# A change to a kernel

A Trainium2 kernel in Tile for eight cores. Each change is traced through the code before it is run; then its result is given, and at the end why.

## The inputs

From the reference program:

~~~python
D_MODEL = 2048
BATCH = 1
SEQ = 256
DEPTH = 2
N_MIXERS = 2
BLOCK = 128
NEG_INF = -1e30
RMS_EPS = 1e-6
FOX_HEAD_DIM = 64
FOX_HEADS = D_MODEL // FOX_HEAD_DIM
FOX_WIDTH = FOX_HEADS * FOX_HEAD_DIM
FOX_IN = 4 * FOX_WIDTH + FOX_HEADS
SWA_HEAD_DIM = 64
SWA_Q_HEADS = D_MODEL // SWA_HEAD_DIM
SWA_KV_HEADS = SWA_Q_HEADS // 8
SWA_GROUP = SWA_Q_HEADS // SWA_KV_HEADS
SWA_WINDOW = 128
SWA_WIDTH = SWA_Q_HEADS * SWA_HEAD_DIM
SWA_KV_WIDTH = SWA_KV_HEADS * SWA_HEAD_DIM
SWA_IN = 2 * SWA_WIDTH + 2 * SWA_KV_WIDTH
ROPE_THETA = 500000.0
ROT_DIM = SWA_HEAD_DIM // 4
N_FOX_LAYERS = (DEPTH + 1) // 2
N_SWA_LAYERS = DEPTH // 2
kernel_name = "fox_swa_sink_interleaved_gated_hybrid"
_drawn_inputs = setup_float32
def setup_float32(seed: int = 0) -> dict:
    key = jax.random.key(0)
    ks = jax.random.split(key, 10)
    x = jax.random.normal(ks[0], (BATCH, SEQ, D_MODEL), jnp.float32)
    norm_g = 1.0 + 0.02 * jax.random.normal(ks[1], (DEPTH, D_MODEL), jnp.float32)
    fox_w_in = jax.random.normal(ks[2], (N_FOX_LAYERS, D_MODEL, FOX_IN), jnp.float32) * D_MODEL ** -0.5
    fox_b_f = (jnp.linspace(1.0, 6.0, FOX_HEADS, dtype=jnp.float32)[None, :]
               + 0.1 * jax.random.normal(ks[3], (N_FOX_LAYERS, FOX_HEADS), jnp.float32))
    fox_w_out = jax.random.normal(ks[4], (N_FOX_LAYERS, FOX_WIDTH, D_MODEL), jnp.float32) * FOX_WIDTH ** -0.5
    swa_w_in = jax.random.normal(ks[5], (N_SWA_LAYERS, D_MODEL, SWA_IN), jnp.float32) * D_MODEL ** -0.5
    swa_sinks = 0.5 * jax.random.normal(ks[6], (N_SWA_LAYERS, SWA_Q_HEADS), jnp.float32)
    swa_w_out = jax.random.normal(ks[7], (N_SWA_LAYERS, SWA_WIDTH, D_MODEL), jnp.float32) * SWA_WIDTH ** -0.5
    final_g = 1.0 + 0.02 * jax.random.normal(ks[8], (D_MODEL,), jnp.float32)
    return {"x": x, "norm_g": norm_g, "fox_w_in": fox_w_in, "fox_b_f": fox_b_f,
            "fox_w_out": fox_w_out, "swa_w_in": swa_w_in, "swa_sinks": swa_sinks,
            "swa_w_out": swa_w_out, "final_g": final_g}
def setup_float32(seed=0):
    import zlib
    import numpy as np
    out = dict(_drawn_inputs(seed))
    spreads = {}
    factors = {'norm_g': 6.62, 'swa_sinks': 60.662, 'final_g': 8.166}
    for name, (base, spread) in spreads.items():
        noise = np.random.default_rng([zlib.crc32(name.encode()), seed]).standard_normal(out[name].shape)
        drawn = base * np.exp(spread * noise) if base else spread * noise
        out[name] = __import__('jax').numpy.asarray(drawn.astype(out[name].dtype))
    for name, factor in factors.items():
        out[name] = (out[name] * factor).astype(out[name].dtype)
    return out
def setup_inputs():
    return {k: jnp.asarray(v).astype(jnp.bfloat16) for k, v in setup_float32(0).items()}
~~~

## The kernel

This version passes the check below.

~~~python
import numpy as np
import ml_dtypes
from concourse import mybir, bass
import concourse.tile as tile
BF = mybir.dt.bfloat16
F16 = mybir.dt.float16
F32 = mybir.dt.float32
AF = mybir.ActivationFunctionType
ALU = mybir.AluOpType
AX = mybir.AxisListType
NEG = -1e30
EPS = 1e-6
ALL8 = ("core_a", "core_b", "hbm")
def input_shard_spec():
    return {
        "fox_w_out": (None, None, ALL8),
        "swa_w_out": (None, None, ALL8),
        "final_g": (ALL8,),
        "x": (None, None, ALL8),
        "norm_g": (None, ALL8),
        "fox_b_f": (None, ALL8),
        "swa_sinks": (None, ALL8),
    }
def _consts():
    p = np.arange(128)
    mask_c = np.where(p[None, :] <= p[:, None], 0.0, NEG)
    mask_w = np.where(p[None, :] > p[:, None], 0.0, NEG)
    sel = np.zeros((128, 4))
    for h in range(4):
        for base in (0, 64, 96):
            sel[base + h, h] = -1.0
    tri = (p[:, None] <= p[None, :]).astype(np.float32)
    cb = np.concatenate([mask_c, mask_w, tri, sel], 1).astype(ml_dtypes.bfloat16)
    inv = 500000.0 ** (-np.arange(8, dtype=np.float32) / 8)
    cos = np.zeros((128, 2, 16), np.float32)
    sin = np.zeros((128, 2, 16), np.float32)
    for b in range(2):
        ang = (p + 128 * b).astype(np.float32)[:, None] * inv[None, :].astype(np.float32)
        cos[:, b] = np.concatenate([np.cos(ang), np.cos(ang)], 1)
        sin[:, b] = np.concatenate([-np.sin(ang), np.sin(ang)], 1)
    cf = np.concatenate([cos.reshape(128, 32), sin.reshape(128, 32)], 1).astype(np.float32)
    unit = np.concatenate([np.ones((128, 32)), np.zeros((128, 32))], 1)
    return cb, cf, np.concatenate([cf, unit], 0).astype(np.float32)
def kernel(tc, ins, outs):
    nc = tc.nc
    x_d = ins["x"][0]
    wi1, wi2 = ins["fox_w_in"][0], ins["swa_w_in"][0]
    wo1_d, wo2_d = ins["fox_w_out"][0], ins["swa_w_out"][0]
    out_d = outs[0][0]
    pid = nc.partition_id()
    cb_np, cf_np, cu_np = _consts()
    cb_d = nc.inline_tensor(cb_np, name="cb_tab")
    cf_d = nc.inline_tensor(cf_np, name="cf_tab")
    cu_d = nc.inline_tensor(cu_np, name="cu_tab")
    id_d = nc.inline_tensor(np.eye(128).astype(ml_dtypes.bfloat16), name="id_tab")
    DVE, ACT, POOL, PE = nc.vector, nc.scalar, nc.gpsimd, nc.tensor
    SYNC = mybir.DependencyInfo(mybir.DependencyClass.Sync, mybir.DependencyReason.DATA)
    from contextlib import ExitStack
    with ExitStack() as es:
        P = es.enter_context(tc.sbuf_pool(name="sb", bufs=1))
        PS = es.enter_context(tc.psum_pool(name="ps", bufs=8))
        def sb(shape, dt, name):
            return P.tile(shape, dt, name=name)
        def ps(shape, dt, name):
            return PS.tile(shape, dt, name=name, tag="bank")
        SY, SC = nc.sync, nc.scalar
        es.enter_context(tc.manual_schedule(engines=None))
        x_o = sb([128, 2, 256], BF, "x_o")
        ident = sb([128, 128], BF, "ident")
        gc = sb([128, 4], BF, "gc")
        wfo = sb([128, 2, 32], BF, "wfo")
        bf_b = sb([128, 4], BF, "bf_b")
        cb = sb([128, 388], BF, "cb")
        cf, cu = sb([128, 64], F32, "cf"), sb([128, 64], F32, "cu")
        sk_b = sb([128, 4], BF, "sk_b")
        gf_b = sb([128, 256], BF, "gf_b")
        SY.dma_start(out=x_o[:], in_=x_d.rearrange("(b p) c -> p b c", p=128))
        SC.dma_start(out=ident[:], in_=id_d[:, :])
        SC.dma_start(out=gc[:, 0:2], in_=ins["norm_g"][0].rearrange("(m p) -> p m", p=128))
        SC.dma_start(out=wfo[:], in_=wi1[bass.ds(pid * 256, 256), 8192:8224].rearrange("(m p) c -> p m c", p=128))
        SC.dma_start(out=bf_b[:], in_=ins["fox_b_f"][0].partition_broadcast(128))
        SC.dma_start(out=gc[:, 2:4], in_=ins["norm_g"][1].rearrange("(m p) -> p m", p=128))
        SC.dma_start(out=sk_b[:], in_=ins["swa_sinks"][0].partition_broadcast(128))
        ACT.preload_act_table_set("natural_log_exp_and_others")
        wqk = sb([128, 2, 8, 2, 256], BF, "wqk")
        wv = sb([128, 2, 8, 256], BF, "wv")
        wg = sb([128, 2, 8, 256], BF, "wg")
        wo1 = sb([128, 2, 8, 256], BF, "wo1")
        w2 = sb([128, 2, 8, 320], BF, "w2")
        w2g = sb([128, 2, 8, 256], BF, "w2g")
        wo2 = sb([128, 2, 8, 256], BF, "wo2")
        def rows(w):
            return w.rearrange("(r m p) c -> p m r c", p=128, m=2)
        wq_v = rows(wi1[:, bass.ds(pid * 256, 256)])
        wk_v = rows(wi1[:, bass.ds(pid * 256 + 2048, 256)])
        wv_v = rows(wi1[:, bass.ds(pid * 256 + 4096, 256)])
        wg_v = rows(wi1[:, bass.ds(pid * 256 + 6144, 256)])
        kvh = pid // 2
        q2_v = rows(wi2[:, bass.ds(pid * 256, 256)])
        odd = pid % 2
        u2_v = rows(wi2[:, bass.ds(kvh * 64 + odd * 256 + 2048, 64)])
        g2_v = rows(wi2[:, bass.ds(pid * 256 + 2560, 256)])
        wo1_v, wo2_v = rows(wo1_d), rows(wo2_d)
        quarters = [(m, slice(4 * j, 4 * j + 4)) for m in range(2) for j in range(2)]
        queue = []
        def load(out, in_, behind=None):
            d = SY.dma_start(out=out, in_=in_)
            queue.append(d)
            if behind is None and len(queue) > 4:
                behind = queue[-5]
            if behind is not None:
                tc.add_manual_dep(d.ins, behind.ins.name, SYNC)
        m, s = quarters[0]
        load(wqk[:, m, s, 0, :], wq_v[:, m, s, :])
        load(wqk[:, m, s, 1, :], wk_v[:, m, s, :])
        wz = sb([128, 256], BF, "wz")
        DVE.memset(wz[:], 0.0)
        mask_c, mask_w, tri_b = (cb[:, i * 128:(i + 1) * 128] for i in range(3))
        cosA, sinA = sb([128, 2, 5, 16], F32, "cosA"), sb([128, 2, 5, 16], F32, "sinA")
        mask2 = mask_c.unsqueeze(1).to_broadcast([128, 2, 128])
        mc4 = sb([128, 4, 129], BF, "mc4")
        mw4 = sb([128, 4, 128], BF, "mw4")
        kP = sb([128, 4, 256], F16, "kP")
        vP = sb([128, 2, 4, 128], F16, "vP")
        CT = sb([128, 2, 128], BF, "CT")
        CB = sb([128, 256], BF, "CB")
        k2P = sb([128, 2, 256], F16, "k2P")
        v2P = [sb([128, 4, 64], F16, f"v2P{b}") for b in range(2)]
        mhalf = sb([128, 2], F32, "mhalf")
        ones_b = sb([128, 1], BF, "ones_b")
        ones_w = sb([128, 128], BF, "ones_w")
        ch = sb([128, 128], F16, "ch")
        cmul = sb([128, 2], F32, "cmul")
        cadd = sb([128, 2], F32, "cadd")
        DVE.memset(kP[:], 0.0)
        DVE.memset(vP[:], 0.0)
        DVE.memset(mhalf[:], -0.5)
        DVE.memset(ones_w[:], 1.0)
        DVE.memset(CT[:], 0.0)
        yall1 = [[sb([128, 8, 128], F16, f"yall1_{b}{m}") for m in range(2)] for b in range(2)]
        xall = [[sb([128, 8, 128], F16, f"xall_{b}{m}") for m in range(2)] for b in range(2)]
        yall2 = [[sb([128, 8, 128], F16, f"yall2_{b}{m}") for m in range(2)] for b in range(2)]
        pall = [sb([128, 8, 1], F32, f"pall_{b}") for b in range(2)]
        fall = [[sb([128, 8, 256], BF, "fall_0")], [sb([128, 8, 128], BF, f"fall_1{n}") for n in range(2)]]
        sall = [sb([128, 8, 1 + b], F32, f"sall_{b}") for b in range(2)]
        xT = [sb([128, 8, 256], F16, f"xT_{m}") for m in range(2)]
        fxa = sb([128, 8, 10], F32, "fxa")
        uall = [sb([128, 8, 64], F16, f"uall_{b}") for b in range(2)]
        dests = [*uall, *xT, fxa, *yall1[0], *yall1[1], *xall[0], *xall[1], *pall, *yall2[0], *yall2[1], *fall[0], *fall[1], *sall]
        cc = es.enter_context(tc.collective(replica_groups=[list(range(8))], shared_outs=[d[:] for d in dests], sems=len(dests)))
        sem_of = {id(d): cc.sems[i] for i, d in enumerate(dests)}
        def gather(dst, src, **pattern):
            s = sem_of[id(dst)]
            inc = cc.remote_dma_broadcast_einops(dst[:], src, remote_sem=s, **(pattern or {"repeat": "R p f -> S p R f"}))
            cc.wait_inc(s, inc, acquire=[dst[:]])
        def row_diags(r, n, name):
            hi, lo = sb([128, n], BF, name + "_hi"), sb([128, n], F32, name + "_lo")
            dg = sb([128, n, 2, 128], BF, name + "_dg")
            DVE.tensor_copy(hi[:], r)
            DVE.tensor_tensor(out=lo[:], in0=r, in1=hi[:], op=ALU.subtract)
            hf = sb([128, n], F32, name + "_hf")
            DVE.tensor_copy(hf[:], hi[:])
            for b in range(n):
                for i, c in enumerate((hf, lo)):
                    DVE.tensor_scalar(out=dg[:, b, i, :], in0=ident[:], scalar1=c[:, b:b + 1], scalar2=None, op0=ALU.mult)
            return dg
        def row_mm(dst, dg):
            n = dg.shape[1]
            for b in range(n):
                for i in range(2):
                    PE.matmul(dst[:, b * 128:(b + 1) * 128], lhsT=ones_w[:], rhs=dg[:, b, i, :], start=(b == 0 and i == 0), stop=(b == n - 1 and i == 1))
        warm_ps = ps([128, 256], F32, "warm_ps")
        def warm(n):
            for _ in range(n):
                PE.matmul(warm_ps[:], lhsT=wz[:, 0:128], rhs=wz[:], start=True, stop=True)
        POOL.memset(ones_b[:], 1.0)
        POOL.memset(cmul[:, 0:1], 1.0 / 2048)
        POOL.memset(cmul[:, 1:2], 64.0 / 2048)
        POOL.memset(cadd[:, 0:1], EPS)
        POOL.memset(cadd[:, 1:2], 64.0 * EPS)
        warm(10)
        gT = sb([128, 4], F32, "gT")
        DVE.tensor_copy(gT[:, 0:2], gc[:, 0:2])
        xTo = sb([128, 2, 256], F16, "xTo")
        for m in range(2):
            pt = ps([128, 256], BF, "xtp")
            for b in range(2):
                PE.transpose(pt[:, b * 128:(b + 1) * 128], x_o[:, b, m * 128:(m + 1) * 128], ident[:])
            x_done = DVE.tensor_scalar(out=xTo[:, m, :], in0=pt[:], scalar1=gT[:, m:m + 1], scalar2=None, op0=ALU.mult)
            if m == 0:
                gather(xT[m], xTo[:, m, :])
        warm(9)
        fps = ps([128, 2, 32], F32, "fps")
        for b in range(2):
            for m in range(2):
                PE.matmul(fps[:, b, :], lhsT=xTo[:, m, b * 128:(b + 1) * 128], rhs=wfo[:, m, :], start=m == 0, stop=m == 1)
        fmsg = sb([128, 8, 2, 5], F32, "fmsg")
        ssq = sb([128, 2], F32, "ssq")
        sqj = [sb([128, 256], F32, f"sqj{b}") for b in range(2)]
        ACT.activation(out=sqj[0][:], in_=x_o[:, 0, :], func=AF.Square, accum_out=ssq[:, 0:1])
        DVE.scalar_tensor_tensor(out=sqj[1][:], in0=x_o[:, 1, :], scalar=1.0, in1=x_o[:, 1, :], op0=ALU.mult, op1=ALU.mult, accum_out=ssq[:, 1:2])
        DVE.tensor_copy(fmsg[:, :, :, 4], ssq[:].unsqueeze(1).to_broadcast([128, 8, 2]))
        DVE.tensor_copy(fmsg[:, :, :, 0:4], fps[:].rearrange("p b (s h) -> p s b h", s=8))
        gather(fxa, fmsg[:].rearrange("p s b c -> p s (b c)"), rearrange="R P S F -> S P R F")
        gather(xT[1], xTo[:, 1, :])
        POOL.tensor_copy(ch[:], ident[:])
        m, s = quarters[1]
        load(wqk[:, m, s, 0, :], wq_v[:, m, s, :], x_done)
        load(wqk[:, m, s, 1, :], wk_v[:, m, s, :])
        for m, s in quarters[2:]:
            load(wqk[:, m, s, 0, :], wq_v[:, m, s, :])
            load(wqk[:, m, s, 1, :], wk_v[:, m, s, :])
        SY.dma_start(out=cb[:], in_=cb_d[:, :])
        for w_t, view in ((wv, wv_v), (wg, wg_v), (wo1, wo1_v)):
            for m, s in quarters:
                load(w_t[:, m, s, :], view[:, m, s, :])
        def load_w2(m, behind=None):
            for j in range(2):
                load(w2[:, m, 4 * j:4 * j + 4, 0:256], q2_v[:, m, 4 * j:4 * j + 4, :], behind)
            load(w2[:, m, :, 256:320], u2_v[:, m, :, :], behind)
        load_w2(0)
        SY.dma_start(out=cf[:], in_=cf_d[:, :])
        SY.dma_start(out=cu[:], in_=cu_d[bass.ds(odd * 128, 128), :])
        xg_done = []
        warm(4)
        qps = ps([128, 2, 256], F32, "qps")
        kps = ps([128, 2, 256], F32, "kps")
        def qk_proj(m, rs, between=None):
            for qk, dst in ((0, qps), (1, kps)):
                if qk == 1 and between is not None:
                    between()
                for r in rs:
                    for c in range(2):
                        PE.matmul(dst[:, c, :], lhsT=wqk[:, m, r, qk, c * 128:(c + 1) * 128], rhs=xT[m][:, r, :],
                                  start=(m == 0 and r == 0 and c == 0), stop=(m == 1 and r == 7 and c == 1))
        qk_proj(0, range(4))
        qk_proj(0, range(4, 8))
        fx = sb([128, 2, 5], F32, "fx")
        DVE.tensor_reduce(out=fx[:].rearrange("p b c -> p (b c)"), in_=fxa[:].rearrange("p r c -> p c r"), axis=AX.X, op=ALU.add)
        ms = sb([128, 2], F32, "ms")
        rstd = sb([128, 2], F32, "rstd")
        DVE.tensor_scalar(out=ms[:], in0=fx[:, :, 4], scalar1=1.0 / 2048, scalar2=EPS, op0=ALU.mult, op1=ALU.add)
        POOL.tensor_tensor(out=rstd[:], in0=ms[:], in1=mhalf[:], op=ALU.pow)
        POOL.tensor_copy(mc4[:, :, 0:128], mask_c.unsqueeze(1).to_broadcast([128, 4, 128]))
        POOL.tensor_copy(mc4[:, :, 128], sk_b[:])
        POOL.tensor_copy(mw4[:, :, 1:128], mask_w[:, 1:128].unsqueeze(1).to_broadcast([128, 4, 127]))
        POOL.tensor_copy(mw4[:, :, 0], sk_b[:])
        z = sb([128, 2, 4], F32, "z")
        for b in range(2):
            DVE.scalar_tensor_tensor(out=z[:, b, :], in0=fx[:, b, 0:4], scalar=rstd[:, b:b + 1], in1=bf_b[:], op0=ALU.mult, op1=ALU.add)
        az = sb([128, 2, 4], F32, "az")
        DVE.scalar_tensor_tensor(out=az[:], in0=z[:], scalar=-1.0, in1=z[:], op0=ALU.mult, op1=ALU.min)
        ez = sb([128, 2, 4], F32, "ez")
        ACT.activation(out=ez[:], in_=az[:], func=AF.Exp)
        lz = sb([128, 2, 4], F32, "lz")
        ACT.activation(out=lz[:], in_=ez[:], func=AF.Ln, bias=1.0)
        ACT.preload_act_table_set("exp_and_others")
        dg1 = row_diags(rstd[:], 2, "r1")
        qk_proj(1, range(4))
        rps = ps([128, 256], F32, "rps")
        row_mm(rps, dg1)
        LF = sb([128, 2, 3, 4], BF, "LF")
        lf, lr = sb([128, 2, 4], F32, "lf"), sb([128, 2, 4], F32, "lr")
        DVE.scalar_tensor_tensor(out=lf[:], in0=z[:], scalar=0.0, in1=lz[:], op0=ALU.min, op1=ALU.subtract)
        DVE.tensor_copy(LF[:, :, 0, :], lf[:])
        DVE.tensor_tensor(out=lr[:], in0=lf[:], in1=LF[:, :, 0, :], op=ALU.subtract)
        DVE.tensor_copy(LF[:, :, 1, :], lr[:])
        DVE.tensor_tensor(out=LF[:, :, 2, :], in0=lr[:], in1=LF[:, :, 1, :], op=ALU.subtract)
        rbc = sb([128, 256], F32, "rbc")
        ACT.activation(out=rbc[:], in_=rps[:], func=AF.Copy)
        lfb = [LF[:, b].rearrange("p i h -> p (i h)") for b in range(2)]
        cps = ps([128, 2, 12], F32, "cps")
        def sum_mm():
            PE.matmul(cps[:, 0, :], lhsT=tri_b, rhs=lfb[0], start=True, stop=False)
            PE.matmul(cps[:, 1, :], lhsT=ones_w[:], rhs=lfb[0], start=False, stop=False)
            PE.matmul(cps[:, 1, :], lhsT=tri_b, rhs=lfb[1], start=False, stop=True)
        qk_proj(1, range(4, 8), sum_mm)
        qT = sb([128, 2, 256], F16, "qT")
        def q_out(c):
            DVE.scalar_tensor_tensor(out=qT[:, c, :], in0=qps[:, c, :], scalar=0.125, in1=rbc[:], op0=ALU.mult, op1=ALU.mult)
        def k_out(c):
            for e in range(2):
                r = slice(e * 64, e * 64 + 64)
                DVE.tensor_tensor(out=kP[r, 2 * c + e, :], in0=kps[r, c, :], in1=rbc[r], op=ALU.mult)
        vps = [ps([128, 256], F32, f"vps{b}") for b in range(2)]
        def v_proj(m, rs):
            for r in rs:
                for b in range(2):
                    PE.matmul(vps[b][:], lhsT=xT[m][:, r, b * 128:(b + 1) * 128], rhs=wv[:, m, r, :],
                              start=(m == 0 and r == 0), stop=(m == 1 and r == 7))
        def v_out(b):
            src = vps[b][:].rearrange("p (r e d) -> p r e d", r=2, e=2)
            for e in range(2):
                ACT.activation(out=vP[:, b, e::2, e * 64:e * 64 + 64], in_=src[:, :, e, :], func=AF.Copy, scale=rstd[:, b:b + 1])
        class Gate:
            def __init__(self, name):
                self.h, self.t, self.g = (sb([128, 128], F32, name + n) for n in "htg")
            def mm(self, w, b, c, xs, between=None):
                self.gp = ps([128, 128], F32, "gp")
                for m in range(2):
                    if m == 1 and between is not None:
                        between()
                    for r in range(8):
                        PE.matmul(self.gp[:], lhsT=w[:, m, r, c * 128:(c + 1) * 128], rhs=xs(m, r), start=(m == 0 and r == 0), stop=(m == 1 and r == 7))
                return self
            def half(self, r_row):
                DVE.scalar_tensor_tensor(out=self.h[:], in0=self.gp[:], scalar=0.5, in1=r_row, op0=ALU.mult, op1=ALU.mult)
                ACT.activation(out=self.t[:], in_=self.h[:], func=AF.Tanh)
                return self
            def out(self, eng=DVE):
                if eng is DVE:
                    DVE.scalar_tensor_tensor(out=self.g[:], in0=self.t[:], scalar=1.0, in1=self.h[:], op0=ALU.add, op1=ALU.mult)
                else:
                    POOL.tensor_tensor(out=self.g[:], in0=self.t[:], in1=self.h[:], op=ALU.mult)
                    POOL.tensor_tensor(out=self.g[:], in0=self.g[:], in1=self.h[:], op=ALU.add)
        def gate1(b, c):
            return Gate(f"g1_{b}{c}").mm(wg, b, c, lambda m, r: xT[m][:, r, b * 128:(b + 1) * 128]).half(rbc[:, b * 128:(b + 1) * 128])
        class Pair:
            def __init__(self, b, c, lay):
                self.b, self.c, self.lay, self.h0 = b, c, lay, 2 * c
                self.name = f"a{lay}_{b}{c}"
                self.nk = 128 * (b + 1) + (1 if lay == 2 and b == 0 else 0)
                self.k0 = 1 if lay == 2 and b == 1 else 0
                self.n = 128 * (b + 1)
                self.e = sb([128, 2, self.nk], F16, self.name + "_e")
                self.p = sb([128, 2, self.n], F16, self.name + "_p") if lay == 2 else self.e
                self.ngm, self.sums, self.rc = (sb([128, 2], F32, self.name + n) for n in ("_ngm", "_sum", "_rc"))
                if self.k0:
                    POOL.memset(self.p[:, :, 0:1], 0.0)
            def mm(self):
                b, h0 = self.b, self.h0
                sp = self.sp = ps([128, 2, self.nk], F32, "sp")
                if self.lay == 1:
                    for i in range(2):
                        PE.matmul(sp[:, i, :], lhsT=cb[:, 384 + h0 + i:385 + h0 + i].to_broadcast([128, 128]), rhs=CB[:, 0:self.n], start=i == 0, stop=False)
                    PE.matmul(sp[:, :, b * 128:], lhsT=ident[:], rhs=mask2, start=False, stop=False)
                    for i in range(2):
                        PE.matmul(sp[:, i, :], lhsT=qT[:, self.c, b * 128:(b + 1) * 128], rhs=kP[:, h0 + i, 0:self.n], start=False, stop=i == 1)
                    return
                if b == 0:
                    PE.matmul(sp[:], lhsT=ident[:], rhs=mc4[:, h0:h0 + 2, :], start=True, stop=False)
                else:
                    PE.matmul(sp[:, :, 0:128], lhsT=ident[:], rhs=mw4[:, h0:h0 + 2, :], start=True, stop=False)
                    PE.matmul(sp[:, :, 128:256], lhsT=ident[:], rhs=mask2, start=False, stop=False)
                for i in range(2):
                    PE.matmul(sp[:, i, self.k0:self.n], lhsT=q2T[b][:, self.c, :], rhs=k2P[:, i, self.k0:self.n], start=False, stop=i == 1)
            def red(self):
                DVE.tensor_reduce(out=self.ngm[:], in_=self.sp[:], axis=AX.X, op=ALU.max, negate=True)
            def exp(self):
                for i in range(2):
                    ACT.activation(out=self.e[:, i, :], in_=self.sp[:, i, :], func=AF.Exp, bias=self.ngm[:, i:i + 1], accum_out=self.sums[:, i:i + 1])
            def norm(self):
                DVE.reciprocal(self.rc[:], self.sums[:])
                for i in range(2):
                    DVE.tensor_scalar(out=self.p[:, i, self.k0:self.n], in0=self.e[:, i, self.k0:self.n], scalar1=self.rc[:, i:i + 1], scalar2=None, op0=ALU.mult)
            def tr(self, on_act):
                nb = self.b + 1
                self.pT = sb([128, 2, nb, 128], F16, self.name + "_pT")
                tp = ps([128, 2, nb, 128], F16, "tp")
                for i in range(2):
                    for kb in range(nb):
                        PE.transpose(tp[:, i, kb, :], self.p[:, i, kb * 128:(kb + 1) * 128], ch[:])
                if on_act:
                    ACT.activation(out=self.pT[:], in_=tp[:], func=AF.Copy)
                else:
                    DVE.tensor_copy(self.pT[:], tp[:])
            def values(self):
                self.yp = ps([128, 128], F32, "yp")
                for i in range(2):
                    for kb in range(self.b + 1):
                        v = vP[:, kb, self.h0 + i, :] if self.lay == 1 else v2P[kb][:].rearrange("p (e a) d -> p e (a d)", e=2)[:, i, :]
                        PE.matmul(self.yp[:], lhsT=v, rhs=self.pT[:, i, kb, :], start=(i == 0 and kb == 0), stop=(i == 1 and kb == self.b))
            def send(self, gate, dst):
                ys = sb([128, 128], F16, self.name + "_ys")
                self.done = DVE.tensor_tensor(out=ys[:], in0=self.yp[:], in1=gate.g[:], op=ALU.mult)
                gather(dst[self.b][self.c], ys[:])
        v_proj(0, range(4))
        cs, rem = sb([128, 2, 4], F32, "cs"), sb([128, 2, 4], F32, "rem")
        q_out(0)
        DVE.tensor_reduce(out=cs[:], in_=cps[:].rearrange("p b (i h) -> p b h i", i=3), axis=AX.X, op=ALU.add)
        DVE.tensor_copy(CT[:, :, 0:4], cs[:])
        DVE.tensor_tensor(out=rem[:], in0=cs[:], in1=CT[:, :, 0:4], op=ALU.subtract)
        DVE.tensor_copy(CT[:, :, 64:68], rem[:])
        DVE.tensor_tensor(out=CT[:, :, 96:100], in0=rem[:], in1=CT[:, :, 64:68], op=ALU.subtract)
        k_out(0)
        q_out(1)
        k_out(1)
        cpt = ps([128, 256], BF, "cpt")
        for b in range(2):
            PE.transpose(cpt[:, b * 128:(b + 1) * 128], CT[:, b, :], ident[:])
        v_proj(0, range(4, 8))
        ACT.activation(out=CB[:], in_=cpt[:], func=AF.Copy)
        a00, a01, a10, a11 = a1 = [Pair(b, c, 1) for b in range(2) for c in range(2)]
        for a in a1:
            a.mm()
        a00.red(), a00.exp(), a01.red(), a01.exp()
        a10.red(), a10.exp()
        a00.norm()
        a11.red(), a11.exp()
        a01.norm()
        v_proj(1, range(8))
        a10.norm()
        a11.norm()
        v_out(0)
        g00 = gate1(0, 0)
        a00.tr(False)
        g00.out()
        a01.tr(False)
        v_out(1)
        g01 = gate1(0, 1)
        a00.values(), a00.send(g00, yall1)
        g01.out()
        a01.values(), a01.send(g01, yall1)
        load_w2(1, a01.done)
        for tab, i in ((cosA, 0), (sinA, 32)):
            POOL.tensor_copy(tab[:, :, 0:4, :], cf[:, i:i + 32].rearrange("p (b f) -> p b f", b=2).unsqueeze(2).to_broadcast([128, 2, 4, 16]))
            POOL.tensor_copy(tab[:, :, 4, :], cu[:, i:i + 32].rearrange("p (b f) -> p b f", b=2))
        a10.tr(False)
        g10 = gate1(1, 0)
        a11.tr(True)
        g10.out()
        a10.values(), a10.send(g10, yall1)
        g11 = gate1(1, 1)
        a11.values()
        g11.out()
        a11.send(g11, yall1)
        x1b = [[sb([128, 128], F16, f"x1b_{b}{c}") for c in range(2)] for b in range(2)]
        sq = [[sb([128, 128], BF, f"sq_{b}{c}") for c in range(2)] for b in range(2)]
        DVE.tensor_copy(gT[:, 2:4], gc[:, 2:4])
        def out1(b, c, between=None):
            op = ps([128, 128], F32, "op")
            PE.matmul(op[:], lhsT=x_o[:, b, c * 128:(c + 1) * 128], rhs=ident[:], start=True, stop=False)
            for m in range(2):
                if m == 1 and between is not None:
                    between()
                for r in range(8):
                    PE.matmul(op[:], lhsT=wo1[:, m, r, c * 128:(c + 1) * 128], rhs=yall1[b][m][:, r, :], start=False, stop=(m == 1 and r == 7))
            xg = sb([128, 128], F16, f"xg_{b}{c}")
            xg_done.append(DVE.tensor_scalar(out=xg[:], in0=op[:], scalar1=gT[:, 2 + c:3 + c], scalar2=None, op0=ALU.mult))
            ACT.activation(out=sq[b][c][:], in_=op[:], func=AF.Square)
            ACT.activation(out=x1b[b][c][:], in_=op[:], func=AF.Copy)
            gather(xall[b][c], xg[:])
        def part_sum(b):
            pp = ps([128, 1], F32, "pp")
            for c in range(2):
                PE.matmul(pp[:], lhsT=sq[b][c][:], rhs=ones_b[:], start=c == 0, stop=c == 1)
            part = sb([128, 1], F32, f"part_{b}")
            DVE.tensor_copy(part[:], pp[:])
            gather(pall[b], part[:])
        POOL.memset(k2P[:], 0.0)
        for b in range(2):
            POOL.memset(v2P[b][:], 0.0)
        out1(0, 0)
        out1(0, 1)
        out1(1, 0, lambda: part_sum(0))
        out1(1, 1)
        for i, (m, s) in enumerate(quarters):
            load(w2g[:, m, s, :], g2_v[:, m, s, :], xg_done[3] if i < 2 else None)
        q2T, rb2, qks, kk = [None, None], [None, None], [None, None], [None, None]
        def rstd_pow(tot, name):
            ms_, r2 = sb([128, 2], F32, name + "_m"), sb([128, 2], F32, name)
            DVE.scalar_tensor_tensor(out=ms_[:], in0=cmul[:], scalar=tot, in1=cadd[:], op0=ALU.mult, op1=ALU.add)
            POOL.tensor_tensor(out=r2[:], in0=ms_[:], in1=mhalf[:], op=ALU.pow)
            return r2
        def rstd2(b):
            ss = sb([128, 1], F32, f"ss2_{b}")
            DVE.tensor_reduce(out=ss[:], in_=pall[b][:, :, 0], axis=AX.X, op=ALU.add)
            return rstd_pow(ss[:], f"r2_{b}")
        qps2, kvps2 = [None, None], [None, None]
        def qkv2(b, m, between=None):
            if m == 0:
                qps2[b], kvps2[b] = ps([128, 256], F32, "qp"), ps([128, 64], F32, "kvp")
            for r in range(8):
                if r == 5 and between is not None:
                    between()
                for dst, w in ((qps2[b], w2[:, m, r, 0:256]), (kvps2[b], w2[:, m, r, 256:320])):
                    PE.matmul(dst[:], lhsT=xall[b][m][:, r, :], rhs=w, start=(m == 0 and r == 0), stop=(m == 1 and r == 7))
        def rope_u(b, r2):
            kvp = kvps2[b]
            qk = sb([128, 5, 64], F16, f"qk_{b}")
            DVE.tensor_scalar(out=qk[:, 4, :], in0=kvp[:], scalar1=r2[:, 0:1], scalar2=None, op0=ALU.mult)
            ra, rr = sb([128, 5, 16], F32, f"ra_{b}"), sb([128, 5, 16], F32, f"rr_{b}")
            done = rope(DVE, b, slice(4, 5), qk, ra, rr)
            gather(uall[b], qk[:, 4, :])
            qks[b] = qk, ra, rr
            return done
        def rope(eng, b, hs, qk, ra, rr):
            eng.tensor_tensor(out=ra[:, hs], in0=qk[:, hs, 0:16], in1=cosA[:, b, hs], op=ALU.mult)
            eng.tensor_tensor(out=rr[:, hs, 0:8], in0=qk[:, hs, 8:16], in1=sinA[:, b, hs, 0:8], op=ALU.mult)
            eng.tensor_tensor(out=rr[:, hs, 8:16], in0=qk[:, hs, 0:8], in1=sinA[:, b, hs, 8:16], op=ALU.mult)
            return eng.tensor_tensor(out=qk[:, hs, 0:16], in0=ra[:, hs], in1=rr[:, hs], op=ALU.add)
        def rope_q(b, r2):
            qk, ra, rr = qks[b]
            ACT.activation(out=qk[:, 0:4, :], in_=qps2[b][:].rearrange("p (h d) -> p h d", h=4), func=AF.Copy, scale=r2[:, 1:2])
            rope(POOL, b, slice(0, 4), qk, ra, rr)
        def kv_in(b):
            kk[b] = sb([128, 2, 64], F16, f"kk_{b}")
            DVE.tensor_copy(kk[b][:], uall[b][:, bass.ds(kvh * 2, 1), :].to_broadcast([128, 2, 64]))
            POOL.tensor_copy(v2P[b][:, 0::3, :], uall[b][:, bass.ds(kvh * 2 + 1, 1), :].to_broadcast([128, 2, 64]))
        def row2(b, dg):
            rp2 = ps([128, 128], F32, "rp2")
            row_mm(rp2, dg)
            rb2[b] = sb([128, 128], F32, f"rb2_{b}")
            ACT.activation(out=rb2[b][:], in_=rp2[:], func=AF.Copy)
        def qk_transpose(b):
            ktp, qtp = ps([128, 128], F16, "ktp"), ps([128, 2, 128], F16, "qtp")
            for m in range(2):
                PE.transpose(qtp[:, m, :], qks[b][0][:, 2 * m:2 * m + 2, :].rearrange("p h d -> p (h d)"), ch[:])
            PE.transpose(ktp[:], kk[b][:].rearrange("p h d -> p (h d)"), ch[:])
            q2 = sb([128, 2, 128], F16, f"q2T_{b}")
            ACT.activation(out=q2[:], in_=qtp[:], func=AF.Copy)
            for e in range(2):
                DVE.tensor_copy(k2P[e * 64:e * 64 + 64, e, b * 128:(b + 1) * 128], ktp[e * 64:e * 64 + 64, :])
            q2T[b] = q2
        def gate2(b, c, between=None):
            return Gate(f"g2_{b}{c}").mm(w2g, b, c, lambda m, r: xall[b][m][:, r, :], between)
        def out2(b, c0, cols, fs):
            fp = ps([128, 128 * len(cols)], F32, "fp")
            for i, c in enumerate(cols):
                PE.matmul(fp[:, i * 128:(i + 1) * 128], lhsT=x1b[b][c][:], rhs=ch[:], start=i == 0, stop=False)
            n = 128 * len(cols)
            for m in range(2):
                for r in range(8):
                    PE.matmul(fp[:], lhsT=yall2[b][m][:, r, :], rhs=wo2[:, m, r, c0:c0 + n], start=False, stop=(m == 1 and r == 7))
            fm, fj = sb([128, n], BF, f"fm_{b}{c0}"), sb([128, n], BF, f"fj_{b}{c0}")
            DVE.tensor_tensor(out=fm[:], in0=fp[:], in1=gf_b[:, c0:c0 + n], op=ALU.mult)
            ACT.activation(out=fj[:], in_=fp[:], func=AF.Square, accum_out=fs)
            return fm
        def finish(b):
            ss, sj, ln, rf = (sb([128, n], F32, f"{nm}_{b}") for nm, n in (("ssf", 1), ("sj", 8 * (b + 1)), ("lnf", 1), ("rf", 1)))
            ACT.activation(out=sj[:], in_=sall[b][:].rearrange("p r c -> p (r c)"), func=AF.Copy, accum_out=ss[:])
            ACT.activation(out=ln[:], in_=ss[:], func=AF.Ln, scale=1.0 / 2048, bias=cadd[:, 0:1])
            ACT.activation(out=rf[:], in_=ln[:], func=AF.Exp, scale=-0.5)
            return rf
        def store(b, rf):
            n = 256 // len(fall[b])
            for eng, q, r0, nr in ((DVE, SY, 0, 2), (ACT, SC if b else SY, 6, 2), (DVE, SY, 2, 2), (DVE, SY, 4, 2)):
                o = sb([128, nr, 256], BF, f"o_{b}_{r0}")
                for i, src in enumerate(fall[b]):
                    dst, s_ = o[:, :, i * n:(i + 1) * n], src[:, r0:r0 + nr, :]
                    if eng is DVE:
                        DVE.tensor_scalar(out=dst, in0=s_, scalar1=rf[:, 0:1], scalar2=None, op0=ALU.mult)
                    else:
                        ACT.activation(out=dst, in_=s_, func=AF.Copy, scale=rf[:, 0:1])
                q.dma_start(out=out_d[b * 128:(b + 1) * 128, r0 * 256:(r0 + nr) * 256], in_=o[:].rearrange("p r c -> p (r c)"))
        b00, b01, b10, b11 = [Pair(b, c, 2) for b in range(2) for c in range(2)]
        r20 = rstd2(0)
        qkv2(0, 0, lambda: part_sum(1))
        dg20 = row_diags(r20[:, 0:1], 1, "r20")
        qkv2(0, 1)
        rope_u(0, r20)
        r21 = rstd2(1)
        rope_q(0, r20)
        qkv2(1, 0)
        row2(0, dg20)
        dg21 = row_diags(r21[:, 0:1], 1, "r21")
        qkv2(1, 1)
        kv_in(0)
        u_done = rope_u(1, r21)
        load(gf_b[:], ins["final_g"][:].partition_broadcast(128), u_done)
        for i, (m, s) in enumerate(quarters):
            load(wo2[:, m, s, :], wo2_v[:, m, s, :], u_done if i < 3 else None)
        rope_q(1, r21)
        qk_transpose(0)
        row2(1, dg21)
        g20 = gate2(0, 0)
        b00.mm(), b01.mm()
        b00.red(), b00.exp(), b01.red(), b01.exp()
        kv_in(1)
        g20.half(rb2[0][:])
        g20.out(POOL)
        g21 = gate2(0, 1)
        b00.norm()
        qk_transpose(1)
        b01.norm()
        def scores_1():
            b10.mm(), b11.mm()
            g21.half(rb2[0][:])
            g21.out(POOL)
            b10.red(), b10.exp(), b11.red(), b11.exp()
        g30 = gate2(1, 0, scores_1)
        b00.tr(False)
        b01.tr(False)
        g30.half(rb2[1][:])
        g31 = gate2(1, 1)
        b10.norm()
        b00.values()
        b01.values()
        b11.norm()
        b00.send(g20, yall2)
        b01.send(g21, yall2)
        b10.tr(True)
        g31.half(rb2[1][:])
        g30.out()
        b11.tr(False)
        g31.out()
        ACT.preload_act_table_set("natural_log_exp_and_others")
        fs0, fs1 = sb([128, 1], F32, "fs_0"), sb([128, 2], F32, "fs_1")
        b10.values(), b10.send(g30, yall2)
        b11.values(), b11.send(g31, yall2)
        fm0 = out2(0, 0, (0, 1), fs0[:])
        gather(fall[0][0], fm0[:])
        gather(sall[0], fs0[:])
        fma = out2(1, 0, (0,), fs1[:, 0:1])
        gather(fall[1][0], fma[:])
        fmb = out2(1, 128, (1,), fs1[:, 1:2])
        gather(fall[1][1], fmb[:])
        gather(sall[1], fs1[:])
        rf0 = finish(0)
        store(0, rf0)
        rf1 = finish(1)
        store(1, rf1)
~~~

## The check

Each version is built for the chip and then run in the instruction-level simulator with its race detector on. The run must end, and the outputs must be finite and agree with the reference within bounds. A version can fail by a data race, a semaphore race, a deadlock, NaN or inf, wrong values, a read of memory that it has not written, or a refusal by the build. The simulator fills memory that was never written with NaN and refuses most reads of bytes that still belong to an earlier tile. Tile gives a tile its slot at its first write; tiles of one tag take their slots in the order in which the code first writes them, while other ready work may be reordered; a deadlock over slots is found when the kernel is built.

## Change 1, to the kernel above

~~~diff
--- before.py
+++ after.py
@@ -79,8 +79,6 @@
         SC.dma_start(out=gc[:, 0:2], in_=ins["norm_g"][0].rearrange("(m p) -> p m", p=128))
         SC.dma_start(out=wfo[:], in_=wi1[bass.ds(pid * 256, 256), 8192:8224].rearrange("(m p) c -> p m c", p=128))
         SC.dma_start(out=bf_b[:], in_=ins["fox_b_f"][0].partition_broadcast(128))
-        SC.dma_start(out=gc[:, 2:4], in_=ins["norm_g"][1].rearrange("(m p) -> p m", p=128))
-        SC.dma_start(out=sk_b[:], in_=ins["swa_sinks"][0].partition_broadcast(128))
         ACT.preload_act_table_set("natural_log_exp_and_others")
         wqk = sb([128, 2, 8, 2, 256], BF, "wqk")
         wv = sb([128, 2, 8, 256], BF, "wv")
@@ -141,18 +139,20 @@
         xall = [[sb([128, 8, 128], F16, f"xall_{b}{m}") for m in range(2)] for b in range(2)]
         yall2 = [[sb([128, 8, 128], F16, f"yall2_{b}{m}") for m in range(2)] for b in range(2)]
         pall = [sb([128, 8, 1], F32, f"pall_{b}") for b in range(2)]
-        fall = [[sb([128, 8, 256], BF, "fall_0")], [sb([128, 8, 128], BF, f"fall_1{n}") for n in range(2)]]
-        sall = [sb([128, 8, 1 + b], F32, f"sall_{b}") for b in range(2)]
+        fall = [sb([128, 8, 2, 128], BF, f"fall_{b}") for b in range(2)]
+        sall = [sb([128, 8, 2], F32, f"sall_{b}") for b in range(2)]
         xT = [sb([128, 8, 256], F16, f"xT_{m}") for m in range(2)]
         fxa = sb([128, 8, 10], F32, "fxa")
         uall = [sb([128, 8, 64], F16, f"uall_{b}") for b in range(2)]
-        dests = [*uall, *xT, fxa, *yall1[0], *yall1[1], *xall[0], *xall[1], *pall, *yall2[0], *yall2[1], *fall[0], *fall[1], *sall]
-        cc = es.enter_context(tc.collective(replica_groups=[list(range(8))], shared_outs=[d[:] for d in dests], sems=len(dests)))
-        sem_of = {id(d): cc.sems[i] for i, d in enumerate(dests)}
+        dests = [*uall, *xT, fxa, *yall1[0], *yall1[1], *xall[0], *xall[1], *pall, *yall2[0], *yall2[1], *sall]
+        halves = [fall[b][:, :, n, :] for b in range(2) for n in range(2)]
+        cc = es.enter_context(tc.collective(replica_groups=[list(range(8))], shared_outs=[d[:] for d in dests] + [d[:] for d in fall], sems=len(dests) + 4))
+        sem_of = {id(d): cc.sems[i] for i, d in enumerate(dests + halves)}
         def gather(dst, src, **pattern):
             s = sem_of[id(dst)]
-            inc = cc.remote_dma_broadcast_einops(dst[:], src, remote_sem=s, **(pattern or {"repeat": "R p f -> S p R f"}))
-            cc.wait_inc(s, inc, acquire=[dst[:]])
+            ap = dst if any(dst is h for h in halves) else dst[:]
+            inc = cc.remote_dma_broadcast_einops(ap, src, remote_sem=s, **(pattern or {"repeat": "R p f -> S p R f"}))
+            cc.wait_inc(s, inc, acquire=[ap])
         def row_diags(r, n, name):
             hi, lo = sb([128, n], BF, name + "_hi"), sb([128, n], F32, name + "_lo")
             dg = sb([128, n, 2, 128], BF, name + "_dg")
@@ -197,8 +197,8 @@
         fmsg = sb([128, 8, 2, 5], F32, "fmsg")
         ssq = sb([128, 2], F32, "ssq")
         sqj = [sb([128, 256], F32, f"sqj{b}") for b in range(2)]
-        ACT.activation(out=sqj[0][:], in_=x_o[:, 0, :], func=AF.Square, accum_out=ssq[:, 0:1])
-        DVE.scalar_tensor_tensor(out=sqj[1][:], in0=x_o[:, 1, :], scalar=1.0, in1=x_o[:, 1, :], op0=ALU.mult, op1=ALU.mult, accum_out=ssq[:, 1:2])
+        for b in range(2):
+            DVE.scalar_tensor_tensor(out=sqj[b][:], in0=x_o[:, b, :], scalar=1.0, in1=x_o[:, b, :], op0=ALU.mult, op1=ALU.mult, accum_out=ssq[:, b:b + 1])
         DVE.tensor_copy(fmsg[:, :, :, 4], ssq[:].unsqueeze(1).to_broadcast([128, 8, 2]))
         DVE.tensor_copy(fmsg[:, :, :, 0:4], fps[:].rearrange("p b (s h) -> p s b h", s=8))
         gather(fxa, fmsg[:].rearrange("p s b c -> p s (b c)"), rearrange="R P S F -> S P R F")
@@ -254,6 +254,8 @@
         ACT.activation(out=ez[:], in_=az[:], func=AF.Exp)
         lz = sb([128, 2, 4], F32, "lz")
         ACT.activation(out=lz[:], in_=ez[:], func=AF.Ln, bias=1.0)
+        SC.dma_start(out=gc[:, 2:4], in_=ins["norm_g"][1].rearrange("(m p) -> p m", p=128))
+        SC.dma_start(out=sk_b[:], in_=ins["swa_sinks"][0].partition_broadcast(128))
         ACT.preload_act_table_set("exp_and_others")
         dg1 = row_diags(rstd[:], 2, "r1")
         qk_proj(1, range(4))
@@ -303,10 +305,13 @@
                     for r in range(8):
                         PE.matmul(self.gp[:], lhsT=w[:, m, r, c * 128:(c + 1) * 128], rhs=xs(m, r), start=(m == 0 and r == 0), stop=(m == 1 and r == 7))
                 return self
-            def half(self, r_row):
+            def half(self, r_row, tanh=True):
                 DVE.scalar_tensor_tensor(out=self.h[:], in0=self.gp[:], scalar=0.5, in1=r_row, op0=ALU.mult, op1=ALU.mult)
+                if tanh:
+                    self.tanh()
+                return self
+            def tanh(self):
                 ACT.activation(out=self.t[:], in_=self.h[:], func=AF.Tanh)
-                return self
             def out(self, eng=DVE):
                 if eng is DVE:
                     DVE.scalar_tensor_tensor(out=self.g[:], in0=self.t[:], scalar=1.0, in1=self.h[:], op0=ALU.add, op1=ALU.mult)
@@ -514,42 +519,37 @@
             q2T[b] = q2
         def gate2(b, c, between=None):
             return Gate(f"g2_{b}{c}").mm(w2g, b, c, lambda m, r: xall[b][m][:, r, :], between)
-        def out2(b, c0, cols, fs):
-            fp = ps([128, 128 * len(cols)], F32, "fp")
-            for i, c in enumerate(cols):
-                PE.matmul(fp[:, i * 128:(i + 1) * 128], lhsT=x1b[b][c][:], rhs=ch[:], start=i == 0, stop=False)
-            n = 128 * len(cols)
+        def out2(b, n, fs):
+            fp = ps([128, 128], F32, "fp")
+            PE.matmul(fp[:], lhsT=x1b[b][n][:], rhs=ch[:], start=True, stop=False)
             for m in range(2):
                 for r in range(8):
-                    PE.matmul(fp[:], lhsT=yall2[b][m][:, r, :], rhs=wo2[:, m, r, c0:c0 + n], start=False, stop=(m == 1 and r == 7))
-            fm, fj = sb([128, n], BF, f"fm_{b}{c0}"), sb([128, n], BF, f"fj_{b}{c0}")
-            DVE.tensor_tensor(out=fm[:], in0=fp[:], in1=gf_b[:, c0:c0 + n], op=ALU.mult)
-            ACT.activation(out=fj[:], in_=fp[:], func=AF.Square, accum_out=fs)
-            return fm
+                    PE.matmul(fp[:], lhsT=yall2[b][m][:, r, :], rhs=wo2[:, m, r, n * 128:(n + 1) * 128], start=False, stop=(m == 1 and r == 7))
+            fm, fj = sb([128, 128], BF, f"fm_{b}{n}"), sb([128, 128], BF, f"fj_{b}{n}")
+            DVE.tensor_tensor(out=fm[:], in0=fp[:], in1=gf_b[:, n * 128:(n + 1) * 128], op=ALU.mult)
+            ACT.activation(out=fj[:], in_=fp[:], func=AF.Square, accum_out=fs[:, n:n + 1])
+            gather(halves[2 * b + n], fm[:])
         def finish(b):
-            ss, sj, ln, rf = (sb([128, n], F32, f"{nm}_{b}") for nm, n in (("ssf", 1), ("sj", 8 * (b + 1)), ("lnf", 1), ("rf", 1)))
+            ss, sj, ln, rf = (sb([128, n], F32, f"{nm}_{b}") for nm, n in (("ssf", 1), ("sj", 16), ("lnf", 1), ("rf", 1)))
             ACT.activation(out=sj[:], in_=sall[b][:].rearrange("p r c -> p (r c)"), func=AF.Copy, accum_out=ss[:])
             ACT.activation(out=ln[:], in_=ss[:], func=AF.Ln, scale=1.0 / 2048, bias=cadd[:, 0:1])
             ACT.activation(out=rf[:], in_=ln[:], func=AF.Exp, scale=-0.5)
             return rf
-        def store(b, rf):
-            n = 256 // len(fall[b])
-            for eng, q, r0, nr in ((DVE, SY, 0, 2), (ACT, SC if b else SY, 6, 2), (DVE, SY, 2, 2), (DVE, SY, 4, 2)):
-                o = sb([128, nr, 256], BF, f"o_{b}_{r0}")
-                for i, src in enumerate(fall[b]):
-                    dst, s_ = o[:, :, i * n:(i + 1) * n], src[:, r0:r0 + nr, :]
-                    if eng is DVE:
-                        DVE.tensor_scalar(out=dst, in0=s_, scalar1=rf[:, 0:1], scalar2=None, op0=ALU.mult)
-                    else:
-                        ACT.activation(out=dst, in_=s_, func=AF.Copy, scale=rf[:, 0:1])
-                q.dma_start(out=out_d[b * 128:(b + 1) * 128, r0 * 256:(r0 + nr) * 256], in_=o[:].rearrange("p r c -> p (r c)"))
+        def store(b, rf, eng, q, r0):
+            o = sb([128, 2, 256], BF, f"o_{b}_{r0}")
+            src = fall[b][:, r0:r0 + 2].rearrange("p r n c -> p r (n c)")
+            if eng is DVE:
+                DVE.tensor_scalar(out=o[:], in0=src, scalar1=rf[:, 0:1], scalar2=None, op0=ALU.mult)
+            else:
+                ACT.activation(out=o[:], in_=src, func=AF.Copy, scale=rf[:, 0:1])
+            q.dma_start(out=out_d[b * 128:(b + 1) * 128, r0 * 256:(r0 + 2) * 256], in_=o[:].rearrange("p r c -> p (r c)"))
         b00, b01, b10, b11 = [Pair(b, c, 2) for b in range(2) for c in range(2)]
         r20 = rstd2(0)
         qkv2(0, 0, lambda: part_sum(1))
         dg20 = row_diags(r20[:, 0:1], 1, "r20")
         qkv2(0, 1)
+        r21 = rstd2(1)
         rope_u(0, r20)
-        r21 = rstd2(1)
         rope_q(0, r20)
         qkv2(1, 0)
         row2(0, dg20)
@@ -565,48 +565,51 @@
         row2(1, dg21)
         g20 = gate2(0, 0)
         b00.mm(), b01.mm()
-        b00.red(), b00.exp(), b01.red(), b01.exp()
+        b00.red(), b00.exp(), b01.red()
         kv_in(1)
-        g20.half(rb2[0][:])
-        g20.out(POOL)
+        g20.half(rb2[0][:], False)
         g21 = gate2(0, 1)
+        qk_transpose(1)
+        b01.exp()
+        g20.tanh(), g20.out(POOL)
         b00.norm()
-        qk_transpose(1)
-        b01.norm()
         def scores_1():
             b10.mm(), b11.mm()
+            b10.red()
+            b01.norm()
             g21.half(rb2[0][:])
             g21.out(POOL)
-            b10.red(), b10.exp(), b11.red(), b11.exp()
+            b11.red(), b10.exp(), b11.exp()
         g30 = gate2(1, 0, scores_1)
         b00.tr(False)
         b01.tr(False)
-        g30.half(rb2[1][:])
         g31 = gate2(1, 1)
         b10.norm()
-        b00.values()
-        b01.values()
+        g30.half(rb2[1][:])
         b11.norm()
-        b00.send(g20, yall2)
-        b01.send(g21, yall2)
+        b00.values(), b00.send(g20, yall2)
+        b01.values(), b01.send(g21, yall2)
         b10.tr(True)
         g31.half(rb2[1][:])
         g30.out()
         b11.tr(False)
         g31.out()
         ACT.preload_act_table_set("natural_log_exp_and_others")
-        fs0, fs1 = sb([128, 1], F32, "fs_0"), sb([128, 2], F32, "fs_1")
+        fs0, fs1 = sb([128, 2], F32, "fs_0"), sb([128, 2], F32, "fs_1")
         b10.values(), b10.send(g30, yall2)
         b11.values(), b11.send(g31, yall2)
-        fm0 = out2(0, 0, (0, 1), fs0[:])
-        gather(fall[0][0], fm0[:])
+        out2(0, 0, fs0)
+        out2(0, 1, fs0)
         gather(sall[0], fs0[:])
-        fma = out2(1, 0, (0,), fs1[:, 0:1])
-        gather(fall[1][0], fma[:])
-        fmb = out2(1, 128, (1,), fs1[:, 1:2])
-        gather(fall[1][1], fmb[:])
+        out2(1, 0, fs1)
+        rf0 = finish(0)
+        store(0, rf0, DVE, SY, 0)
+        out2(1, 1, fs1)
         gather(sall[1], fs1[:])
-        rf0 = finish(0)
-        store(0, rf0)
+        for r0 in (2, 4, 6):
+            store(0, rf0, DVE, SY, r0)
         rf1 = finish(1)
-        store(1, rf1)
+        store(1, rf1, DVE, SY, 0)
+        store(1, rf1, ACT, SC, 6)
+        store(1, rf1, DVE, SY, 2)
+        store(1, rf1, DVE, SY, 4)
~~~

### Trace

1. The hunks, in order:
   - Head of file: the `SC.dma_start` loads of `gc[:, 2:4]` and `sk_b` are removed.
   - Collective: `fall` becomes two [128, 8, 2, 128] tiles, `sall` becomes two [128, 8, 2] tiles, four `halves` views get semaphores, and `gather` takes a view.
   - `ssq[:, 0:1]` moves from ACT to DVE.
   - After `lz`: the two removed loads reappear.
   - `Gate.half` gains a `tanh` flag.
   - `out2`, `finish` and `store` are rewritten for halves, with tag "bank" tiles `fp`.
   - `r21 = rstd2(1)` moves ahead of `rope_u(0, r20)`.
   - Layer 2 attention and the tail are reordered.

2. Moved load of `gc[:, 2:4]`. The question is whether a reader now comes before it. `DVE.tensor_copy(gT[:, 0:2], gc[:, 0:2])` reads only columns 0 and 1, still loaded at the head. Columns 2 and 3 are read by `DVE.tensor_copy(gT[:, 2:4], gc[:, 2:4])`, written after `a11.send(g11, yall1)`, far below `lz`. The load precedes its reader in the text, so the dependency exists. This half closes.

3. Moved load of `sk_b`. The same question, with the text taken line by line after the `fx` reduction:
   - `DVE.tensor_scalar(out=ms[:], ...)`
   - `POOL.tensor_tensor(out=rstd[:], ...)`
   - `POOL.tensor_copy(mc4[:, :, 0:128], ...)`
   - `POOL.tensor_copy(mc4[:, :, 128], sk_b[:])`
   - `POOL.tensor_copy(mw4[:, :, 1:128], ...)`
   - `POOL.tensor_copy(mw4[:, :, 0], sk_b[:])`
   - `z`, `az`, `ez`, `lz`
   - `SC.dma_start(out=sk_b[:], in_=ins["swa_sinks"][0].partition_broadcast(128))`

   Both Pool readers of `sk_b` stand before its only write. `sk_b = sb([128, 4], BF, "sk_b")` only names the tile, and no memset touches it.

4. Could the dependency tracker still put the DMA ahead of the copies? Dependencies are recorded as each instruction is traced. At the first Pool copy the access history of `sk_b` holds no write, so there is nothing to wait for. The later DMA sees two readers and is ordered behind them as a write after read. The tracker therefore enforces the wrong order instead of repairing it: copies first, load second. Execution speed cannot help, because the DMA must wait for the Pool copies. Since a tile also receives its slot at its first write, the copies read a tile that has none yet. On every schedule and every core the four sink values per partition come from unwritten bytes.

5. Consequence if such a read went through. `mc4[:, h0:h0 + 2, :]` is the moving operand of the block 0 score matmul, 2 × 129 columns, with column 128 holding the sink. `mw4[:, :, 0]` plays that part for block 1. NaN there would reach `red`, `exp` and the outputs. The read itself comes earlier than that.

6. Collective hunk. Semaphore count: 2 `uall`, 2 `xT`, 1 `fxa`, 4 `yall1`, 4 `xall`, 2 `pall`, 4 `yall2`, 2 `sall` make 21, plus 4 halves is 25, equal to `len(dests) + 4`. `sem_of` is indexed over `dests + halves`, so each half has its own semaphore, and the list keeps the view objects alive so that `id` stays unique. `halves[2 * b + n]` selects block b, half n: index 0 is (0, 0), index 3 is (1, 1). Each view is [128, 8, 128], matching `S p R f` for a [128, 128] source. `store` reads `fall[b][:, r0:r0 + 2]`, spanning both halves, and both `wait_inc` acquires of that block come first in the text. The wait code of the collective is not printed, but each half has one gather.

7. `ssq`: both columns are now DVE accumulator outputs, written before `DVE.tensor_copy(fmsg[:, :, :, 4], ...)`. Same shapes, both inputs in SBUF at partition 0. Closes.

8. `Gate.half(..., False)` skips the tanh for `g20`. Does `t` get written before use? `g20.tanh(), g20.out(POOL)` follows after `b01.exp()`, and the tanh is first in that line. `g21`, `g30` and `g31` use the default. Closes.

9. PSUM slots in the reordered part. First writes on PE run: `gp` of `g20`, `sp` of `b00`, `sp` of `b01`, `gp` of `g21`, `qtp`, `ktp`, `gp` of `g30`, `sp` of `b10`: eight. The ninth, `sp` of `b11`, needs a free bank, and the `g20` bank is one that can serve, freed by `g20.half`, which sits on DVE after `b01.red()` and `kv_in(1)`, none of which needs a later bank. ACT runs `b00.exp`, the `q2` copy, then `b01.exp`, with inputs from earlier PE work. DVE in `scores_1` runs `b10.red`, `b01.norm`, `g21.half`, `b11.red`; ACT runs the `g21` tanh, then `b10.exp`. No ring is seen.

10. Tail. `fs0` and `fs1` are [128, 2], both columns written by `accum_out=fs[:, n:n + 1]` for n = 0 and 1 before their `sall` gathers, and `sj` has 16 columns for 8 × 2 values. `finish(0)` precedes `out2(1, 1)` on ACT, but it needs only the block 0 gathers, already sent. Stores cover `r0` = 0, 2, 4, 6 for both blocks. `r21` ahead of `rope_u(0, r20)` follows `part_sum(1)`, issued inside `qkv2(0, 0)`. These close.

11. Weighing. The `sk_b` read before its only write is certain on every schedule; the other hunks close on the printed lines. The forecast is a failure through a read of memory never written, met at the first `sk_b` copy into `mc4`. NaN in the scores is what would follow if that read were let through, so it ranks second.

Verdict before the run: it reads memory that it has not written, or goes out of bounds (chance of passing: 3 in 100).

### Result

The version read memory that it had not written, or went out of bounds.

~~~text
concourse.bass_interp.WorkerFailure: Worker process crashed during simulation: 1 (exit code 1), 2 (exit code 1), 5 (exit code 1), 7 (exit code 1)
Worker 1 raised RuntimeError: Attempt to read data for sbuf tensor sk_b_117 (id: 14) accessed memory that's uninitialized
(The other workers' errors are in this exception's `raised`, and on stderr.)
~~~

## Trying a fix

Steps 3 and 4 found it: the message's `sk_b_117`, uninitialized on worker 1, is the tile whose Pool copies precede its moved load. A repair must put the load before both readers; moving the copies keeps the load's late place. `gc[:, 2:4]` needs no mending.

~~~diff
--- before.py
+++ after.py
@@ -243,7 +243,5 @@
         POOL.tensor_tensor(out=rstd[:], in0=ms[:], in1=mhalf[:], op=ALU.pow)
         POOL.tensor_copy(mc4[:, :, 0:128], mask_c.unsqueeze(1).to_broadcast([128, 4, 128]))
-        POOL.tensor_copy(mc4[:, :, 128], sk_b[:])
         POOL.tensor_copy(mw4[:, :, 1:128], mask_w[:, 1:128].unsqueeze(1).to_broadcast([128, 4, 127]))
-        POOL.tensor_copy(mw4[:, :, 0], sk_b[:])
         z = sb([128, 2, 4], F32, "z")
         for b in range(2):
@@ -257,4 +255,6 @@
         SC.dma_start(out=gc[:, 2:4], in_=ins["norm_g"][1].rearrange("(m p) -> p m", p=128))
         SC.dma_start(out=sk_b[:], in_=ins["swa_sinks"][0].partition_broadcast(128))
+        POOL.tensor_copy(mc4[:, :, 128], sk_b[:])
+        POOL.tensor_copy(mw4[:, :, 0], sk_b[:])
         ACT.preload_act_table_set("exp_and_others")
         dg1 = row_diags(rstd[:], 2, "r1")
~~~

Both copies now follow the only write of `sk_b`, so each waits for its DMA, and the score matmuls that read `mc4` and `mw4` come much later. Pool waits for a load that needs nothing from Pool after `rstd`, so no ring forms, and no tile is added. The remaining risk is a fault that the crash hid in the half views of `fall` or in the reordered PSUM banks, which weighs little. Chance of passing: 88 in 100.

The patched version passed the check.

The pass bears out that `sk_b` was the only fault the check met, though the patched version was not run on a chip. It cures the fault: both copies now wait for the load, and both moved loads keep their late place. In exchange, later Pool work stands behind that wait. Putting the `sk_b` load above the two copies would also serve, at the cost of part of the change. The two hunks were tested only together.

## Why change 1 failed

The rule that decides the case comes from the tracing order: in code without loops, like this kernel, Tile by itself gives a read no dependency on a write that is traced after it. Before the change, the load stood at the head of the kernel, above both copies, and that order alone protected them.

By the code, a chip (not run) would copy whatever bytes lay there into the sink columns of `mc4` and `mw4`, so the layer 2 softmax could use wrong sinks.

The trace in hindsight. The forecast was right. Steps 3 and 4 decided it: the text order of readers and write, and a tracker that enforces that order instead of repairing it. The run stopped at the read itself, as step 5 expected, before any NaN score. Recounts agree: 21 + 4 = 25 semaphores, eight bank tiles before the `sp` of `b11`, 2 × 129 columns. Step 4's remark on the missing slot was not tested apart, since the message speaks of uninitialized memory. Step 6 rested in part on library code that is not shown, "The wait code of the collective is not printed"; the patched version keeps that hunk and passed.

To carry over. When a load is moved later in a Tile kernel, find every reader in the text that needs the loaded data and check that each still stands below the load, because a read does not wait for a write that is traced after it.
